# A change to a kernel

A Trainium2 kernel in raw Bass. Each change is traced through the code before it is run; then its result is given, and at the end why.

## The inputs

From the reference program:

~~~python
D_MODEL = 1024
BATCH = 1
SEQ = 256
DEPTH = 1
DEC_BATCH = 8
DEC_SEQ = 4
PAST_LEN = 256
PAGE_SIZE = 128
HEAD_DIM = 64
N_HEADS_MOBA = D_MODEL // (2 * HEAD_DIM)
N_HEADS_WIN = D_MODEL // (2 * HEAD_DIM)
MOBA_BLOCK = 256
MOBA_TOPK = 3
Q_CHUNK = 128
WIN_PATTERNS = ((128, 1), (512, 4), (2048, 16))
WIN_MAX = 2048
BAND_Q = 128
N_EXPERTS = 32
TOP_K = 4
D_EXPERT = D_MODEL
SWIGLU_LIMIT = 7.0
SWIGLU_ALPHA = 1.702
LN_EPS = 1e-5
RMS_EPS = 1e-6
ATTN_SCALE = HEAD_DIM ** -0.5
DN_ALPHA = (2 * DEPTH) ** 0.25
DN_BETA = (8 * DEPTH) ** -0.25
kernel_name = 'hybrid_moba_longnet_moe_step'
~~~

The reference program's inputs, by name, type and shape:

~~~text
x_prompt: float32 [1, 256, 1024]
x_sample: float32 [8, 4, 1024]
cache_k_moba: float32 [1, 20, 128, 8, 64]
cache_v_moba: float32 [1, 20, 128, 8, 64]
state_k_win: float32 [1, 8, 256, 8, 64]
state_v_win: float32 [1, 8, 256, 8, 64]
page_table: int32 [8, 2]
w_in: float32 [1, 1024, 3072]
gn_moba: float32 [1, 512]
gn_win: float32 [1, 512]
w_out: float32 [1, 1024, 1024]
ln1_g: float32 [1, 1024]
ln1_b: float32 [1, 1024]
w_router: float32 [1, 1024, 32]
b_router: float32 [1, 32]
w_gate_up: float32 [1, 32, 1024, 2048]
b_gate_up: float32 [1, 32, 2048]
w_down: float32 [1, 32, 1024, 1024]
b_down: float32 [1, 32, 1024]
ln2_g: float32 [1, 1024]
ln2_b: float32 [1, 1024]
~~~

## The kernel

This version passes the check below. Parts that the changes do not touch are left out, as marked.

~~~python
from contextlib import ExitStack
import numpy as np
import concourse.bass as bass
from concourse import mybir
F32 = mybir.dt.float32
I32 = mybir.dt.int32
U32 = mybir.dt.uint32
ALU = mybir.AluOpType
ACT = mybir.ActivationFunctionType
AXX = mybir.AxisListType.X
D = 1024
KC = D // 128
SEQ = 256
DB, DS = 8, 4
NS = DB * DS
T = SEQ + NS
TILES = ((0, 128), (128, 128), (256, NS))
H, HD = 8, 64
G = 512
PAST = 256
PAGE = 128
E, TOPK = 32, 4
PAIRS = E // 2
SLOTS = 64
CHUNKS = -(-T // SLOTS)
PATTERNS = ((128, 1), (512, 4), (2048, 16))
ALPHA = 2.0 ** 0.25
SCALE = HD ** -0.5
LN_EPS, RMS_EPS = 1e-5, 1e-6
LIMIT, SWISH = 7.0, 1.702
NEG = -1e30
# ... lines 32 to 38 stand in the diff
C_HEAD = C_SEL + 2 * SLOTS
C_MEAN = C_HEAD + H
C_END = C_MEAN + 128
# ... lines 42 to 49 left out
def constant_tables():
    keep = np.zeros((128, C_END), np.float32)
# ... lines 52 to 79 left out
class Count:
    def __init__(self, sem):
        self.sem, self.n = sem, 0
    def on(self, ins, by=1):
        ins.then_inc(self.sem, by)
        self.n += by
        return self.n
def build_layer(nc, x_prompt, x_sample, cache_k, cache_v, state_k, state_v, page_table, w_in, gn_moba,
# ... lines 88 to 93 left out
    def place(name, shape, at=None, dt=F32):
        size = 4 * int(np.prod(shape[1:]))
        if at is None:
            at = cursor[0]
            cursor[0] += size + (-size) % 32
        assert at + size <= nc.sbuf_usable_end, (name, at + size - nc.sbuf_usable_end)
        return nc.alloc_sbuf_tensor_at(name, shape, dt, offset=at)
    keep = place("keep", [128, C_END])
    ident, tri, ones = keep[:, C_ID:C_ID + 128], keep[:, C_TRI:C_TRI + 128], keep[:, C_ONE:C_ONE + 128]
    hx = place("hx", [128, 3, D])
# ... lines 104 to 107 left out
    outT = place("outT", [128, KC, T], at=acc_at)
    otS = place("otS", [128, 4, HD], at=acc_at + 9216)
    sampM = place("sampM", [128, G], at=acc_at + 10240)
# ... lines 111 to 113 left out
    ln_g, ln_b = place("ln_g", [128, D]), place("ln_b", [128, D])
    idx_u = place("idx_u", [128, 3, 8], dt=U32)
    small = place("small", [128, 512])
    posm = place("posm", [128, 3, E])
# ... lines 118 to 120 left out
    share_at = cursor[0]
# ... lines 122 to 127 left out
    pick = place("pick", [128, 3, 2 * SLOTS])
# ... lines 129 to 134 left out
    top_at = cursor[0]
    xtok = place("xtok", [128, D])
    ln_gs, ln_bs = place("ln_gs", [128, 256]), place("ln_bs", [128, 256])
    wrt = place("wrt", [128, KC, E], at=share_at)
    brt = place("brt", [128, E], at=share_at + 1024)
# ... lines 140 to 148 stand in the diff
    headS = place("headS", [128, 2, 384])
    headPT = [place(f"headPT{i}", [128, 2, 384]) for i in range(2)]
# ... lines 151 to 154 left out
    at = [ring_at + 16384 * n for n in range(RING)]
# ... lines 156 to 164 left out
    kring = place("kring", [128, KRING, 2, G], at=at[5])
    wblk = place("wblk", [128, 3, KC, 256], at=at[6])
# ... lines 167 to 173 stand in the diff
    bank = [nc.alloc_psum_tensor(f"bank{i}", [128, 512], F32) for i in range(8)]
    names = """ident_in consts_in x_in0 x_in1 x_in2 pages_in w_in_landed0 w_in_landed1 w_in_landed2 wout_in0 wout_in1
        wout_in2 wout_in3 k_landed0 k_landed1 k_landed2 k_landed3 v_landed0 v_landed1 v_landed2 v_landed3 ln1_in
        router_in bdn_in ln2_in x_turned xT_even xT_odd projected proj_copied kv_turned vtok_ready kstage_ready
        k_stored0 k_stored1 gn_turned gn_ready head_scored head_summed head_maxed head_exped head_scaled probs_turned
        probs_copied head_mixed out_taken squared msq_done msq_taken msq_rooted outT_ready
# ... lines 180 to 187 stand in the diff
        y_ready mixed added y_varied y_rooted y_scaled y_centred y_gained hx_gained y_normed y_done y_moments y_shared
        sums_whole copies_out
        results_out dve_done pool_done dve_moe pass_added""".split()
    names += [f"half_in{u}" for u in range(10)]
    sems = {n: nc.alloc_semaphore(n) for n in names}
    S = type("Semaphores", (), sems)
# ... lines 194 to 198 left out
    k_stored = [sems[f"k_stored{i}"] for i in range(2)]
# ... lines 200 to 210 left out
    def columns(n):
        col[0] += n
        assert col[0] <= 512
        return col[0] - n
    c_max, c_sum, c_rec = columns(32), columns(32), columns(32)
    c_smax, c_ssum, c_srec, c_sssq = columns(4), columns(4), columns(4), columns(4)
    c_stat, c_mv = columns(36), columns(12)
# ... lines 218 to 223 stand in the diff
        return ap.unsqueeze(2).broadcast_to([ap.shape[0], ap.shape[1], n])
    key_jobs = [(m // 8, m // 4 % 2, m % 4) for m in range(16)]
    BLOCKS = [(g, kind, half) for g in range(2) for kind, half in ((0, 0), (1, 0), (0, 1), (1, 1), (2, 0), (2, 1))]
# ... lines 227 to 248 left out
        return max([p for p in range(n) if mix_bank(p) == mix_bank(n)], default=None)
    def jobs_to(table, slot):
# ... lines 251 to 257 stand in the diff
    assert 2 * UNITS % RING == 0
    ROUNDS = 2 * UNITS // RING
# ... lines 260 to 265 left out
    def skip(eng, sem, i, n, first=0):
        eng.wait_ge(sem, i * n + first)
        eng.sem_inc(sem, n)
    def further_passes(eng, more, none, first=lambda: None, last=lambda: None, otherwise=lambda: None):
        eng.wait_ge(S.route_ready, 1)
# ... lines 271 to 289 left out
    def _(sp):
        for t, (t0, n) in enumerate(TILES):
# ... lines 292 to 334 left out
        for slot in range(1, SLOTS_P):
# ... lines 336 to 346 left out
        def load_unit(p, odd, u, to=None, sem=None):
# ... lines 348 to 383 left out
        sp.dma_start(ln_g[:, :], ln1_g[0:1, :].broadcast_to([128, D])).then_inc(S.ln1_in, 16)
        sp.dma_start(ln_b[:, :], ln1_b[0:1, :].broadcast_to([128, D])).then_inc(S.ln1_in, 16)
# ... lines 386 to 400 left out
        for b in range(2):
            sp.wait_ge(k_stored[b], K_STORED[b])
        for u in range(4, 6):
            load_unit(0, 0, u)
# ... lines 405 to 412 stand in the diff
            r, c = slice(NS * q, NS * q + NS), slice(256 * q, 256 * q + 256)
            sp.dma_start(ln_gs[r, :], ln2_g[0:1, c].broadcast_to([NS, 256])).then_inc(S.ln2_in, 16)
            sp.dma_start(ln_bs[r, :], ln2_b[0:1, c].broadcast_to([NS, 256])).then_inc(S.ln2_in, 16)
# ... lines 416 to 468 left out
        for half in range(2):
# ... lines 470 to 476 left out
    def _(pool):
# ... lines 478 to 491 left out
        def store(g, kind, t, rows, sem):
            to_p, to_s = kv_out[g][kind]
            t0, n = TILES[t]
# ... lines 495 to 531 left out
        def add_bias(x, t, gained, done, nth):
            n = TILES[t][1]
            for half in range(2):
                c = slice(512 * half, 512 * half + 512)
                pool.wait_ge(gained, 2 * nth + half + 1)
                nc.gpsimd.tensor_tensor(x[0:n, t, c], x[0:n, t, c], ln_b[0:n, c], ALU.add).then_inc(done, 1)
# ... lines 538 to 543 stand in the diff
    def _(pe):
        def turn(out, in_):
            return nc.tensor.transpose(out, in_, ident[0:in_.shape[0], 0:in_.shape[0]])
        pe.wait_ge(S.ident_in, 16)
        for t, (t0, n) in enumerate(TILES):
# ... lines 549 to 582 left out
        def head_scores(n):
# ... lines 584 to 587 left out
            for part in range(2):
                for r in range(2):
                    rows = slice(64 * r, 64 * r + 64)
# ... lines 591 to 596 left out
        def turn_rows(i, slot):
            g, t = divmod(i, 3)
            t0, rows = TILES[t]
# ... lines 600 to 643 left out
        def samp_mix(q):
# ... lines 645 to 654 left out
            for c in range(3):
                for b4 in range(4):
                    p = slice(32 * b4, 32 * b4 + 32)
                    lhs = sampPT[:, q % 2, c, p] if c < 2 else sampPT[0:NS, q % 2, 2, p]
# ... lines 659 to 668 left out
        def head_mix(n):
# ... lines 670 to 680 left out
            for part in range(2):
                for r in range(2):
                    v = vtok[:, part, g, 64 * (2 * j + r):64 * (2 * j + r) + 64]
                    rows = slice(64 * r, 64 * r + 64)
# ... lines 685 to 689 left out
        def turn_samples(g):
            pe.wait_ge(S.outs_normed, g + 1)
            for n in range(2):
                turn(bank[4][0:64, 128 * n:128 * n + 128], otS[:, 2 * g + n, :]).then_inc(S.outs_turned, 1)
        def out_bank(t, half):
            return bank[5][NS * half:NS * half + NS, :] if t == 2 else bank[2 * t + half][:, :]
        def out_product(t, half, k):
            t0, rows = TILES[t]
            kw = {"tile_position": (0, NS * half)} if t == 2 else {}
            return nc.tensor.matmul(out_bank(t, half), outT[:, k, t0:t0 + rows], wout[:, k, 512 * half:512 * half + 512],
                                    start=(k == 0), stop=(k == KC - 1), **kw)
# ... lines 701 to 704 left out
        def out_part(step):
            if step == 24:
                pe.wait_ge(S.outT_ready, 1)
# ... lines 708 to 714 left out
                pe.wait_ge(S.probs_copied, 16)
                out_first(1, (0, 1))
# ... lines 717 to 722 stand in the diff
        for slot in range(STEPS):
            if slot < SLOTS_P:
                project(slot)
# ... lines 726 to 733 stand in the diff
                head_scores(SCORE[slot])
            if slot in KROWS:
# ... lines 736 to 743 left out
                samp_mix(SAMP_MIX[slot])
            if slot in TURN:
# ... lines 746 to 820 stand in the diff
        def add_biases():
            pe.wait_ge(S.combT_ready, 1)
            pe.wait_ge(S.bdn_in, 16)
            for j in range(4):
                t, half = divmod(j, 2)
                t0, rows = TILES[t]
                if j >= 2:
                    pe.wait_ge(S.added, j - 1)
                nc.tensor.matmul(bank[4 + half][0:rows, :], combT[:, t0:t0 + rows],
                                 bdn[:, 512 * half:512 * half + 512], start=True, stop=True).then_inc(S.spread_down, 1)
            pe.wait_ge(S.added, 3)
            for q in range(4):
# ... lines 833 to 835 left out
                ins = nc.tensor.matmul(bank[4][r, 256:512], combT[:, SEQ:T], bdn[:, c], start=True, stop=True,
                                       tile_position=(0, NS * q))
# ... lines 838 to 845 stand in the diff
                                           start=(t == 0), stop=(t == 2))
                ins.then_inc(S.gathered, 1)
        def turn_slots(i, a):
            pe.wait_ge(S.xtok_ready, i * 2 + 2)
            for k in range(4 * a, 4 * a + 4):
# ... lines 851 to 857 stand in the diff
                    w = first
                    pe.wait_ge(S.first_in, 16)
# ... lines 860 to 872 left out
        def turn_weights(i, copied_before):
            pe.wait_ge(S.picked, i * 2 + 2)
            pe.wait_ge(S.xtok_ready, copied_before)
# ... lines 876 to 878 left out
        def turn_act(i, copied_before, halves=(0, 1)):
            for a in halves:
                pe.wait_ge(S.act_ready, i * 4 + (2 * a + 2))
                if a == 0:
                    pe.wait_ge(S.xtok_ready, copied_before)
# ... lines 884 to 914 left out
        def combine(i):
            pe.wait_ge(S.y_ready, i * 2 + 2)
            pe.wait_ge(S.spread_ready, i + 1)
            for j in range(5):
                t, half = divmod(j, 2)
                t0, rows = TILES[t]
# ... lines 921 to 924 left out
                                           ybuf[:, 512 * half:512 * half + 512], start=True, stop=True)
                else:
# ... lines 927 to 934 stand in the diff
                for e in range(2):
                    ins = nc.tensor.matmul(bank[n][64 * e:64 * e + 64, :],
                                           keep[r, C_SEL + SLOTS * e:C_SEL + SLOTS * (e + 1)],
                                           bias_rows[r, :], start=True, stop=False, tile_position=(32 * n, 64 * e))
            ins.then_inc(S.bias_used, 1)
        def finish(i, m, odd, m_next, following=True):
# ... lines 941 to 943 left out
            down(i, m, odd, {0: lambda: turn_slots(i + 1, 0),
# ... lines 945 to 954 stand in the diff
            finish(m * 2 + 1, m, 1, m + 1)
# ... lines 956 to 976 left out
        def keep_sums(t, half, stop=False):
# ... lines 978 to 1036 left out
        def none(i, m, odd):
            for sem, n in ((S.gathered, 2), (S.slots_turned, 2), (S.bias_used, 1), (S.unit_used, UNITS - 2), (S.gate_up_done, 4),
# ... lines 1039 to 1052 left out
    def _(act):
        act.dma_start(ident, keep_table[:, C_ID:C_ID + 128]).then_inc(S.ident_in, 16)
# ... lines 1055 to 1060 stand in the diff
        for k in range(1, KC, 2):
            act.wait_ge(S.x_turned, k + 1)
            copy(xT[:, k, :], bank[k][:, 0:T]).then_inc(S.xT_odd, 1)
        act.dma_start(att[:, :], att_table[:, 0:A_END]).then_inc(S.att_in, 16)
        act.dma_start(blk64[:, :], att_table[:, A_END:A_END + 128]).then_inc(S.blk_in, 16)
        def k_rows(i):
            rows = TILES[i % 3][1]
            act.wait_ge(S.kv_turned, i + 1)
            if i >= 2:
                act.wait_ge(k_stored[i % 2], stored_after(i))
            copy(kstage[i % 2][0:rows, :], bank[5][0:rows, :]).then_inc(S.kstage_ready, 1)
# ... lines 1072 to 1076 left out
        def exponentials(n):
            for r in range(2):
                for t, cols in ((0, slice(256, 384)), (1, slice(0, 256))):
                    act.wait_ge(S.head_maxed, 4 * n + 2 * r + t + 1)
                    nc.scalar.activation(headS[:, r, cols], headS[:, r, cols], ACT.Exp, bias=s_(c_max + 4 * n + 2 * r + t),
                                         accum_out=s_(c_sum + 4 * n + 2 * r + t)).then_inc(S.head_exped, 1)
# ... lines 1083 to 1102 left out
        def root_samples(g):
            act.wait_ge(S.rms_summed, g + 1)
            nc.scalar.activation(s_(c_sssq + 2 * g, 2), s_(c_sssq + 2 * g, 2), ACT.Sqrt).then_inc(S.rms_rooted, 1)
        for slot in range(STEPS):
# ... lines 1107 to 1131 left out
            if slot == 19:
                root_means(4, slice(0, 4), 0)
# ... lines 1134 to 1141 stand in the diff
            act.wait_ge(varied, nth + 1)
            nc.scalar.activation(mv[:, 1:2], mv[:, 1:2], ACT.Sqrt).then_inc(rooted, 1)
        def normalise(x, t, scaled, centred, nth):
            n = TILES[t][1]
            mv = s_(c_mv + 4 * t, 4, slice(0, n))
            act.wait_ge(scaled, nth + 1)
            for half in range(2):
                c = slice(512 * half, 512 * half + 512)
                nc.scalar.activation(x[0:n, t, c], x[0:n, t, c], ACT.Identity, bias=mv[:, 2:3],
                                     scale=mv[:, 1:2]).then_inc(centred, 1)
        def copy_turned(nth):
            t0, rows = TILES[ORDER[nth]]
# ... lines 1154 to 1173 stand in the diff
                copy(xtok[:, 512 * a:512 * a + 512], bank[6 + a][:, :]).then_inc(S.xtok_ready, 1)
        def take_slots(i):
            for a in range(2):
                act.wait_ge(S.slots_turned, i * 2 + (a + 1))
                copy(xg[:, 4 * a:4 * a + 4, :], bank[7 - a][:, :].rearrange("p (k s) -> p k s", k=4)).then_inc(S.xg_ready, 1)
# ... lines 1179 to 1186 left out
        def take_turned(i, halves=(0, 1)):
            for a in halves:
                act.wait_ge(S.act_turned, i * 2 + (a + 1))
                copy(actT[:, 4 * a:4 * a + 4, :], bank[7 - a][:, :].rearrange("p (k s) -> p k s", k=4)).then_inc(
                    S.actT_ready, 1)
        def take_down(i):
# ... lines 1193 to 1200 stand in the diff
        def between_pairs(i):
            take_gathered(i + 1)
# ... lines 1203 to 1222 left out
        def none(i, m, odd):
            for sem, n in ((S.xtok_ready, 2), (S.xg_ready, 2), (S.sigmoided, 4), (S.spread_ready, 1), (S.actT_ready, 2), (S.y_ready, 2)):
# ... lines 1225 to 1235 left out
        mv = s_(c_mv, 4)
        for half in range(2):
# ... lines 1238 to 1242 left out
    def _(dve):
        step = Count(S.dve_done)
        def link(ins):
            dve.wait_ge(step.sem, step.on(ins))
        V = nc.vector
# ... lines 1248 to 1253 left out
        def v_rows(slot):
            b, t = divmod(slot, 2)
            g, _, half = BLOCKS[b]
# ... lines 1257 to 1318 left out
        def scale_out(nth, n, count):
            m = slice(n % 4, n % 4 + count)
            dve.wait_ge(S.msq_rooted, nth + 1)
            link(V.reciprocal(msq[:, m, :], msq[:, m, :]))
            V.tensor_tensor(outT[:, n:n + count, 0:SEQ], outT[:, n:n + count, 0:SEQ], msq[:, m, :],
                            ALU.mult).then_inc(S.outT_ready, 1)
        def samp_squares(g):
# ... lines 1326 to 1330 left out
            V.tensor_scalar(a, a, 1.0 / HD, RMS_EPS, ALU.mult, ALU.add).then_inc(S.rms_summed, 1)
        def samp_norm(g):
            o, a = otS[:, 2 * g:2 * g + 2, :], s_(c_sssq + 2 * g, 2)
            dve.wait_ge(S.rms_rooted, g + 1)
            link(V.reciprocal(a, a))
            V.tensor_tensor(o, o, spread_over(a, HD), ALU.mult).then_inc(S.outs_normed, 1)
        def samp_place(g):
            for quad in range(2):
                dve.wait_ge(S.outs_turned, 2 * g + 2)
                src = bank[4][0:64, 128 * quad:128 * quad + 128].rearrange("p (b j r q) -> p r j b q", b=4, j=4, r=2)
                for r in range(2):
                    dst = outT[64 * r:64 * r + 64, 4 * g:4 * g + 4, SEQ + 16 * quad:SEQ + 16 * quad + 16]
                    step.on(V.tensor_copy(dst.rearrange("p j (b q) -> p j b q", b=4), src[:, r]))
# ... lines 1344 to 1350 stand in the diff
                samp_scale(SAMP_TURN[slot])
            if slot < SLOTS_P and is_v(slot):
# ... lines 1353 to 1359 stand in the diff
                dve.wait_ge(S.gn_ready, 1)
            if slot in MSQ:
# ... lines 1362 to 1378 left out
            if slot == 19:
                samp_squares(0)
                scale_out(0, 0, 4)
                samp_norm(0)
            if slot == 20:
# ... lines 1384 to 1395 stand in the diff
            link(V.bn_aggr(mv[:, 0:2], s_(c_stat + 12 * t, 12, slice(0, n)).rearrange("p (a c) -> p a c", a=2)))
            V.tensor_scalar(mv[:, 1:2], mv[:, 1:2], LN_EPS, None, ALU.add).then_inc(varied, 1)
        def scales(t, nth, rooted, scaled):
            mv = s_(c_mv + 4 * t, 4, slice(0, TILES[t][1]))
            dve.wait_ge(rooted, nth + 1)
            link(V.reciprocal(mv[:, 1:2], mv[:, 1:2]))
            V.scalar_tensor_tensor(mv[:, 2:3], mv[:, 0:1], -1.0, mv[:, 1:2], ALU.mult, ALU.mult).then_inc(scaled, 1)
        def gain(x, t, nth, centred, gained):
            n = TILES[t][1]
            for half in range(2):
# ... lines 1406 to 1422 stand in the diff
        idx = s_(c_idx, 24).rearrange("p (t k) -> p t k", t=3)
        chosen, weighted = (rtmp[:, :, a * TOPK * E:(a + 1) * TOPK * E].rearrange("p t (k e) -> p t k e", k=TOPK)
                            for a in range(2))
        def choose(nth):
# ... lines 1427 to 1433 stand in the diff
            link(V.max_index(idx_u[:, t, :], top[:, t, :], lg[:, t, :]))
            link(V.tensor_copy(idx[:, t, :], idx_u[:, t, :]))
            link(V.tensor_tensor(chosen[:, t], keep[:, C_IOTA:C_IOTA + E].unsqueeze(1).broadcast_to([128, TOPK, E]),
                                 spread_over(idx[:, t, 0:TOPK], E), ALU.is_equal))
# ... lines 1438 to 1449 stand in the diff
            link(V.tensor_reduce(tot, expo, AXX, ALU.add))
            link(V.reciprocal(tot, tot))
# ... lines 1452 to 1454 left out
            dve.wait_ge(step.sem, step.n)
            for t in range(3):
                V.tensor_reduce(comb[:, t, :], weighted[:, t].rearrange("p k e -> p e k"), AXX,
                                ALU.add).then_inc(S.weights_ready, 1)
# ... lines 1459 to 1497 stand in the diff
                            posm[:, :, pair_of(p)].unsqueeze(3).broadcast_to(per_slot), ALU.is_equal).then_inc(S.picked, 1)
        def weigh_slots(i, p):
            dve.wait_ge(S.pickw_turned, i)
            dve.wait_ge(S.picked, i * 2 + 1)
            V.tensor_tensor(pickw4, pick4, comb[:, :, pair_of(p)].unsqueeze(3).broadcast_to(per_slot),
                            ALU.mult).then_inc(S.picked, 1)
        def swiglu(i, first=0, end=4):
            dve.wait_ge(S.act_turned, i * 2)
            for n in range(first, end + 1):
                if n < end:
# ... lines 1508 to 1513 left out
                    V.scalar_tensor_tensor(up[:, c], up[:, c], 1.0, gate[:, c], ALU.add, ALU.mult).then_inc(S.dve_moe, 1)
                if n > first:
# ... lines 1516 to 1518 left out
                    V.tensor_tensor(up[:, c], up[:, c], sig[:, c], ALU.mult).then_inc(S.act_ready, 1)
        def add_mixed(i):
            for j in range(5):
# ... lines 1522 to 1526 left out
                V.tensor_tensor(o, o, new, ALU.add).then_inc(S.added, 1)
        def start_sums():
            for j in range(4):
                t, half = divmod(j, 2)
                c = slice(512 * half, 512 * half + 512)
                dve.wait_ge(S.spread_down, j + 1)
                V.scalar_tensor_tensor(acc[:, t, c], hx[:, t, c], ALPHA, bank[4 + half][:, :],
                                       ALU.mult, ALU.add).then_inc(S.added, 1)
# ... lines 1535 to 1544 stand in the diff
        swiglu(0)
        with dve.Fori(0, PAIRS - 2) as i:
# ... lines 1547 to 1554 left out
        def more(i, p, c, m, odd):
# ... lines 1556 to 1560 left out
            dve.sem_inc(S.pass_added, 1)
        def none(i, m, odd):
            for sem, n in ((S.picked, 2), (S.clipped, 4), (S.dve_moe, 8), (S.act_ready, 4), (S.added, 5)):
                skip(dve, sem, i, n, 5 if sem is S.added else 0)
# ... lines 1565 to 1580 left out
        mv = [s_(c_mv + 4 * t, 4) for t in range(3)]
# ... lines 1582 to 1605 left out
        for half in range(2):
# ... lines 1607 to 1615 left out
        for half in range(2):
# ... lines 1617 to 1640 left out
~~~

## The check

Each version is built for the chip and then run in the instruction-level simulator with its race detector on. The run must end, and the outputs must be finite and agree with the reference within bounds. A version can fail by a data race, a semaphore race, a deadlock, NaN or inf, wrong values, a read of memory that it has not written, or a refusal by the build. The simulator fills memory that was never written with NaN and refuses most reads of bytes that still belong to an earlier tile. The race detector takes semaphore waits and drains, with what follows from them, as order. Queue order serves between TensorE's matmuls and transposes, except in the row-tile case below; on another engine it does not order a compute instruction's write after an earlier compute instruction's read, whatever the distance. It also counts as data races, when nothing orders them, two engines on one PSUM bank and 32-partition quadrant, reads included; two matmuls from different row tiles of one tiling mode into one bank and quadrant; and two Pool instructions in which different Q7 cores both read or both write the same 16 partitions, the cores being counted from each operand's start partition. A wait on an engine's compute instruction covers its earlier compute instructions. Most reads of SBUF or PSUM bytes last written under another tensor's name are refused, padding included.

## Change 1, to the kernel above

~~~diff
--- before.py
+++ after.py
@@ -32,7 +32,7 @@
 UNITS = 12
 RING = 8
 KRING, KTURNED = 4, 6
-ORDER = (0, 2, 1)
+ORDER = (2, 0, 1)
 SLOPES = [2.0 ** (-8.0 * (h + 1) / H) for h in range(H)]
 C_ID, C_TRI, C_ONE, C_IOTA = 0, 128, 256, 384
 C_SEL = C_IOTA + CHUNKS * SLOTS
@@ -140,9 +140,9 @@
     mask3 = place("mask3", [128, 3, E], at=share_at + 1152)
     lg = place("lg", [128, 3, E], at=share_at + 1536)
     page_sb = place("page_sb", [1, 16], at=share_at + 1920, dt=I32)
-    gn_rows = place("gn_rows", [KC, 128], at=share_at + 1984)
-    gnT = place("gnT", [128, KC], at=share_at + 2496)
-    blk64 = place("blk64", [128, 128], at=share_at + 2560)
+    gn_rows = place("gn_rows", [3 * KC, 128], at=share_at + 1984)
+    gnT = place("gnT", [128, 3 * KC], at=share_at + 2496)
+    blk64 = place("blk64", [128, 128], at=share_at + 2592)
     cursor[0] = share_at + 4096
     att = place("att", [128, A_END])
     headB = place("headB", [128, 2, 384])
@@ -167,7 +167,7 @@
     wout = place("wout", [128, KC, D], at=at[6])
     cursor[0] = top_at
     msq = place("msq", [128, 4, SEQ])
-    upper = place("upper", [NS, 512], at=top_at)
+    upper = place("upper", [NS, 512], at=top_at + 4096)
     headPT.append(place("headPT3", [128, 2, 384]))
     sampS = place("sampS", [128, SW])
     sampP = place("sampP", [128, SW])
@@ -180,8 +180,9 @@
         keys_turned keys_copied_act keys_copied_dve samp_scored samp_summed samp_maxed samp_exped samp_scaled
         samp_turned samp_copied samp_mixed samp_taken qblk_ready rms_summed rms_rooted outs_normed
         outs_turned outT_scaled attended hx_varied hx_scaled hx_rooted upper_ready hx_centred
-        hx_ready hx_last hx_turned hxT_ready routed logits_used expo_ready masks_ready
-        weights_ready counted comb_turned combT_ready spread_down route_ready unit0 unit1 unit2 unit3 unit4
+        hx_ready hx_last hx_raw hx_halved hx_turned hxT_ready router_folded router_summed routed logits_read logits_used
+        expo_ready masks_ready placed first_picked
+        weights_ready comb_turned combT_ready spread_down route_ready unit0 unit1 unit2 unit3 unit4
         unit5 unit6 unit7 unit_used first_in att_in blk_in gn_in bias_in bias_used picked gathered xtok_ready
         slots_turned xg_ready
         gate_up_done clipped sigmoided act_ready act_turned actT_ready pickw_turned spread_ready down_done
@@ -218,6 +219,7 @@
     c_top, c_diff, c_exp, c_tot, c_idx = columns(24), columns(12), columns(12), columns(3), columns(24)
     c_cnt = columns(20)
     c_junk = columns(64)
+    c_folded, c_consts = columns(2 * E), columns(2 * E)
     def s_(c, n=1, rows=slice(0, 128)):
         return small[rows, c:c + n]
     def spread_over(ap, n):
@@ -251,7 +253,7 @@
         return sum(s < slot for s in table)
     def stored_after(i):
         return 16 * sum(DB if n == 5 else 1 for n in range(i % 2, i, 2))
-    LOGIT_BANK = (7, 0, 1)
+    TURN_BANKS = ((4, 6), (4, 6), (6, 7))
     K_STORED = (3 * 16, (2 + DB) * 16)
     def pair_of(p):
         return slice(2 * p, 2 * p + 2) if isinstance(p, int) else bass.ds(p * 2, 2)
@@ -405,8 +407,8 @@
         sp.wait_ge(S.attended, 5)
         for u in range(7, 9):
             load_unit(0, 0, u)
-        sp.wait_ge(S.hx_ready, 4)
-        sp.wait_ge(S.hx_last, 2)
+        sp.wait_ge(S.hx_ready, 5)
+        sp.wait_ge(S.hx_last, 1)
         sp.dma_start(ln_g[:, :], ln2_g[0:1, :].broadcast_to([128, D])).then_inc(S.ln2_in, 16)
         sp.dma_start(ln_b[:, :], ln2_b[0:1, :].broadcast_to([128, D])).then_inc(S.ln2_in, 16)
         for q in range(4):
@@ -538,6 +540,11 @@
         pool.wait_ge(S.ln1_in, 32)
         for nth in range(2):
             add_bias(hx, ORDER[nth], S.hx_gained, S.hx_ready, nth)
+        low = hx[:, ORDER[2], 0:512]
+        pool.wait_ge(S.hx_centred, 5)
+        nc.gpsimd.tensor_tensor(low, low, ln_g[:, 0:512], ALU.mult).then_inc(S.hx_halved, 1)
+        pool.wait_ge(S.hx_halved, 1)
+        nc.gpsimd.tensor_tensor(low, low, ln_b[:, 0:512], ALU.add).then_inc(S.hx_ready, 1)
         pool.wait_ge(S.ln2_in, 160)
         add_bias(acc, 0, S.y_gained, S.y_normed, 0)
     @block.tensor
@@ -717,6 +724,10 @@
             if step == 27:
                 out_first(1, (2, 3))
             if step == 28:
+                pe.wait_ge(S.router_folded, 1)
+                pe.wait_ge(S.samp_taken, 4)
+                nc.tensor.matmul(bank[7][:, 0:2 * E], ones, s_(c_folded, 2 * E), start=True,
+                                 stop=True).then_inc(S.router_summed, 1)
                 pe.wait_ge(S.outT_scaled, 1)
                 pe.wait_ge(S.kstage_ready, 6)
                 out_first(2, range(4))
@@ -726,8 +737,8 @@
             else:
                 out_part(slot)
             if slot == 1:
-                pe.wait_ge(S.gn_in, 32)
-                turn(bank[7][:, 0:KC], gn_rows[:, :]).then_inc(S.gn_turned, 1)
+                pe.wait_ge(S.gn_in, 64)
+                turn(bank[7][:, 0:3 * KC], gn_rows[:, :]).then_inc(S.gn_turned, 1)
             if slot in MSQ:
                 mean_squares(MSQ[slot])
             if slot in SCORE:
@@ -746,75 +757,104 @@
                 head_turn(TURN[slot])
             if slot in MIX:
                 head_mix(MIX[slot])
-            if slot in (20, 28):
+            if slot in (20, 27):
                 turn_samples(0 if slot == 20 else 1)
-        def turn_hx(nth):
+        def turn_hx(nth, a):
             t = ORDER[nth]
             rows = TILES[t][1]
-            for a in range(2):
-                if nth < 2:
-                    pe.wait_ge(S.hx_ready, 2 * nth + a + 1)
-                else:
-                    pe.wait_ge(S.hx_last, a + 1)
-                if nth:
-                    pe.wait_ge(S.hxT_ready, 2 * nth)
-                for k in range(4 * a, 4 * a + 4):
-                    ins = turn(bank[4 + 2 * a][:, 128 * (k % 4):128 * (k % 4) + rows], hx[0:rows, t, 128 * k:128 * k + 128])
-                ins.then_inc(S.hx_turned, 1)
+            out = bank[TURN_BANKS[nth][a]]
+            pe.wait_ge(S.hx_raw, 2 * nth + a + 1)
+            if nth:
+                pe.wait_ge(S.hxT_ready, 2 * nth)
+            for k in range(4 * a, 4 * a + 4):
+                ins = turn(out[:, 128 * (k % 4):128 * (k % 4) + rows], hx[0:rows, t, 128 * k:128 * k + 128])
+            ins.then_inc(S.hx_turned, 1)
         def logits_product(nth):
             t = ORDER[nth]
             t0, rows = TILES[t]
-            if nth == 0:
-                pe.wait_ge(S.router_in, 32)
+            pe.wait_ge(S.logits_read, nth)
             for k in range(KC):
                 if k % 4 == 0:
                     pe.wait_ge(S.hxT_ready, 2 * nth + k // 4 + 1)
-                ins = nc.tensor.matmul(bank[LOGIT_BANK[nth]][0:rows, 0:E], outT[:, k, t0:t0 + rows], wrt[:, k, :],
+                ins = nc.tensor.matmul(bank[5][0:rows, E * nth:E * nth + E], outT[:, k, t0:t0 + rows], wrt[:, k, :],
                                        start=(k == 0), stop=(k == KC - 1))
             ins.then_inc(S.routed, 1)
-        def keep_warm(n, tiles_done):
-            pe.wait_ge(S.hx_varied, tiles_done)
-            for _ in range(n):
-                nc.tensor.matmul(bank[5][:, :], ident, keep[:, 0:512], start=True, stop=True)
+        few, first_tile, last_tile = mask3[0:NS, 2, :], mask3[:, 0, :], mask3[:, 1, :]
+        def place_early():
+            pe.wait_ge(S.masks_ready, 2)
+            pe.wait_ge(S.hxT_ready, 4)
+            out = bank[4]
+            nc.tensor.matmul(out[:, 0:E], ones[0:NS, :], few, start=True, stop=False)
+            nc.tensor.matmul(out[0:NS, E:2 * E], tri[0:NS, 0:NS], few, start=False, stop=False)
+            nc.tensor.matmul(out[:, 0:E], tri, first_tile, start=False, stop=True).then_inc(S.placed, 1)
+        def place_last():
+            out = bank[5]
+            pe.wait_ge(S.logits_read, 3)
+            for n, rows in ((0, 128), (1, 32)):
+                at = out[0:rows, E * n:E * n + E]
+                nc.tensor.matmul(at, ones[0:NS, 0:rows], few, start=(n == 0), stop=False)
+                nc.tensor.matmul(at, ones[:, 0:rows], first_tile, start=False, stop=False)
+            pe.wait_ge(S.masks_ready, 3)
+            nc.tensor.matmul(out[0:32, E:2 * E], ones[:, 0:32], last_tile, start=False, stop=False)
+            nc.tensor.matmul(out[:, 0:E], tri, last_tile, start=False, stop=True).then_inc(S.placed, 1)
+        def gather_first(nth):
+            t = ORDER[nth]
+            rows = TILES[t][1]
+            if nth == 0:
+                pe.wait_ge(S.first_picked, 1)
+            if nth < 2:
+                pe.wait_ge(S.hx_ready, 2 * nth + 2)
+            else:
+                pe.wait_ge(S.picked, 1)
+            for k in range(KC):
+                if nth == 2 and k == 0:
+                    pe.wait_ge(S.hx_ready, 5)
+                if nth == 2 and k == 4:
+                    pe.wait_ge(S.hx_last, 1)
+                ins = nc.tensor.matmul(bank[7 - k // 4][:, 128 * (k % 4):128 * (k % 4) + 128],
+                                       hx[0:rows, t, 128 * k:128 * k + 128], pick[0:rows, t, :],
+                                       start=(nth == 0 and k % 4 == 0), stop=(nth == 2))
+                if nth == 2 and k < 2:
+                    ins.then_inc(S.gathered, 1)
+                if nth == 2 and k % 4 == 3:
+                    ins.then_inc(S.slots_turned, 1)
         pe.wait_ge(wout_in[2], 16)
         pe.wait_ge(wout_in[3], 16)
-        pe.wait_ge(S.outT_ready, 3)
-        for half in range(2):
-            for k in range(4, KC):
-                ins = out_product(0, half, k)
-            ins.then_inc(S.attended, 1)
         pe.wait_ge(S.outT_scaled, 2)
         for k in range(4, KC):
             for half in range(2):
                 ins = out_product(2, half, k)
         ins.then_inc(S.attended, 1)
-        for k in range(4, KC):
+        pe.wait_ge(S.outT_ready, 2)
+        for half in range(2):
+            for k in (4, 5):
+                out_product(0, half, k)
+        turn_hx(0, 0)
+        turn_hx(0, 1)
+        pe.wait_ge(S.outT_ready, 3)
+        for half in range(2):
+            for k in (6, 7):
+                ins = out_product(0, half, k)
+            ins.then_inc(S.attended, 1)
+        logits_product(0)
+        for k in (4, 5):
+            out_product(1, 0, k)
+        turn_hx(1, 0)
+        turn_hx(1, 1)
+        for k in (6, 7):
             ins = out_product(1, 0, k)
         ins.then_inc(S.attended, 1)
-        turn_hx(0)
+        logits_product(1)
         for k in range(4, KC):
             ins = out_product(1, 1, k)
         ins.then_inc(S.attended, 1)
-        logits_product(0)
-        turn_hx(1)
-        logits_product(1)
-        keep_warm(5, 2)
-        turn_hx(2)
+        turn_hx(2, 0)
+        place_early()
+        turn_hx(2, 1)
         logits_product(2)
-        keep_warm(3, 3)
-        pe.wait_ge(S.masks_ready, 3)
-        for t, (t0, rows) in enumerate(TILES):
-            for s in range(t + 1):
-                r = TILES[s][1]
-                lhs = (tri if s == t else ones)[0:r, 0:rows]
-                nc.tensor.matmul(bank[3][0:rows, E * t:E * t + E], lhs, mask3[0:r, s, :], start=(s == 0), stop=(s == t))
-        for s in range(3):
-            r = TILES[s][1]
-            ins = nc.tensor.matmul(bank[3][0:32, 3 * E:4 * E], ones[0:r, 0:32], mask3[0:r, s, :], start=(s == 0), stop=(s == 2))
-        ins.then_inc(S.counted, 1)
-        keep_warm(1, 3)
         def turn_comb():
             pe.wait_ge(S.weights_ready, 3)
+            pe.wait_ge(S.route_ready, 1)
             for t, (t0, rows) in enumerate(TILES):
                 ins = turn(bank[4][0:E, t0:t0 + rows], comb[0:rows, t, :])
             ins.then_inc(S.comb_turned, 1)
@@ -838,8 +878,7 @@
             ins.then_inc(S.spread_down, 1)
         def gather(i, turned_before):
             pe.wait_ge(S.picked, i * 2 + 1)
-            if turned_before is not None:
-                pe.wait_ge(S.actT_ready, turned_before)
+            pe.wait_ge(S.actT_ready, turned_before)
             for a in range(2):
                 for t, (t0, rows) in enumerate(TILES):
                     ins = nc.tensor.matmul(bank[6 + a][:, :], pick[0:rows, t, :], hx[0:rows, t, 512 * a:512 * a + 512],
@@ -851,7 +890,10 @@
                 ins = turn(bank[7 - a][:, 128 * (k % 4):128 * (k % 4) + 128], xtok[:, 128 * k:128 * k + 128])
             ins.then_inc(S.slots_turned, 1)
         def gate_up(i, m, odd, between={}):
-            begin_gate_up(i)
+            if isinstance(i, int) and i == 0:
+                pe.wait_ge(S.xg_ready, 2)
+            else:
+                begin_gate_up(i)
             for k in range(KC):
                 w = ring[slot_of(odd, k)]
                 if isinstance(i, int) and i == 0 and k == 0:
@@ -927,8 +969,11 @@
                     ins = mix_samples(bank[4], True)
                 ins.then_inc(S.mixed, 1)
         def begin_gate_up(i):
-            pe.wait_ge(S.xg_ready, i * 2 + 2)
-            pe.wait_ge(S.act_ready, i * 4)
+            if isinstance(i, int) and i == 0:
+                pe.wait_ge(S.hx_raw, 6)
+            else:
+                pe.wait_ge(S.xg_ready, i * 2 + 2)
+                pe.wait_ge(S.act_ready, i * 4)
             pe.wait_ge(S.bias_in, i * 64 + 64)
             for n in range(4):
                 r = slice(32 * n, 32 * n + 2)
@@ -945,10 +990,10 @@
                              1: lambda: (pe.wait_ge(S.actT_ready, i * 2 + 2), turn_slots(i + 1, 1))})
             if following:
                 gate_up(i + 1, m_next, 1 - odd, {3: lambda: combine(i)})
-        gather(0, None)
-        turn_slots(0, 0)
-        turn_slots(0, 1)
-        pe.wait_ge(S.route_ready, 1)
+        begin_gate_up(0)
+        place_last()
+        for nth in range(3):
+            gather_first(nth)
         gate_up(0, 0, 0, {1: turn_comb, 3: add_biases})
         with pe.Fori(0, PAIRS // 2 - 1) as m:
             finish(m * 2, m, 0, m)
@@ -1055,6 +1100,8 @@
         act.dma_start(page_sb[:, :], page_table.rearrange("b j -> (b j)").unsqueeze(0)).then_inc(S.pages_in, 16)
         act.dma_start(gn_rows[0:4, :], gn_moba.rearrange("a (k p) -> (a k) p", p=128)).then_inc(S.gn_in, 16)
         act.dma_start(gn_rows[4:8, :], gn_win.rearrange("a (k p) -> (a k) p", p=128)).then_inc(S.gn_in, 16)
+        act.dma_start(gn_rows[8:16, :], ln1_g.rearrange("a (k p) -> (a k) p", p=128)).then_inc(S.gn_in, 16)
+        act.dma_start(gn_rows[16:24, :], ln1_b.rearrange("a (k p) -> (a k) p", p=128)).then_inc(S.gn_in, 16)
         act.dma_start(keep[:, C_TRI:C_END], keep_table[:, C_TRI:C_END]).then_inc(S.consts_in, 16)
         def copy(out, in_, **kw):
             return nc.scalar.activation(out, in_, ACT.Copy, **kw)
@@ -1134,8 +1181,8 @@
                 root_samples(0)
             if slot == 26:
                 root_means(6, slice(0, 2), 1)
+                root_samples(1)
             if slot == 27:
-                root_samples(1)
                 root_means(8, slice(2, 4), 2)
         def root(t, varied, rooted, nth):
             mv = s_(c_mv + 4 * t, 4, slice(0, TILES[t][1]))
@@ -1154,20 +1201,20 @@
             for a in range(2):
                 act.wait_ge(S.hx_turned, 2 * nth + a + 1)
                 copy(outT[:, 4 * a:4 * a + 4, t0:t0 + rows],
-                     bank[4 + 2 * a][:, :].rearrange("p (k c) -> p k c", k=4)[:, :, 0:rows]).then_inc(S.hxT_ready, 1)
-        root(ORDER[0], S.hx_varied, S.hx_rooted, 0)
-        normalise(hx, ORDER[0], S.hx_scaled, S.hx_centred, 0)
-        act.wait_ge(S.attended, 3)
-        act.wait_ge(S.outT_ready, 3)
+                     bank[TURN_BANKS[nth][a]][:, :].rearrange("p (k c) -> p k c", k=4)[:, :, 0:rows]).then_inc(
+                         S.hxT_ready, 1)
+        act.wait_ge(S.attended, 1)
         copy(upper[:, :], bank[5][NS:2 * NS, :]).then_inc(S.upper_ready, 1)
-        root(ORDER[1], S.hx_varied, S.hx_rooted, 1)
-        normalise(hx, ORDER[1], S.hx_scaled, S.hx_centred, 1)
-        copy_turned(0)
+        for nth in range(2):
+            root(ORDER[nth], S.hx_varied, S.hx_rooted, nth)
+            copy_turned(nth)
+            normalise(hx, ORDER[nth], S.hx_scaled, S.hx_centred, nth)
+        copy_turned(2)
         root(ORDER[2], S.hx_varied, S.hx_rooted, 2)
-        copy_turned(1)
-        copy_turned(2)
-        act.wait_ge(S.logits_used, 3)
-        nc.scalar.activation(s_(c_exp, 12), s_(c_diff, 12), ACT.Exp).then_inc(S.expo_ready, 1)
+        normalise(hx, ORDER[2], S.hx_scaled, S.hx_centred, 2)
+        def take_exponents():
+            act.wait_ge(S.logits_used, 3)
+            nc.scalar.activation(s_(c_exp, 12), s_(c_diff, 12), ACT.Exp).then_inc(S.expo_ready, 1)
         def take_gathered(i):
             for a in range(2):
                 act.wait_ge(S.gathered, i * 2 + (a + 1))
@@ -1193,8 +1240,9 @@
             act.wait_ge(S.down_done, i + 1)
             for half in range(2):
                 copy(ybuf[:, 512 * half:512 * half + 512], bank[4 + half][:, :]).then_inc(S.y_ready, 1)
-        take_gathered(0)
+        act.sem_inc(S.xtok_ready, 2)
         take_slots(0)
+        take_exponents()
         act.wait_ge(S.comb_turned, 1)
         copy(combT[:, :], bank[4][0:E, 0:T]).then_inc(S.combT_ready, 1)
         sigmoids(0)
@@ -1344,7 +1392,18 @@
             dve.wait_ge(step.sem, step.n)
             o = outT[:, 4 * g:4 * g + 4, SEQ:T]
             V.tensor_tensor(o, o, spread_over(gnT[:, 4 * g:4 * g + 4], NS), ALU.mult).then_inc(S.outT_scaled, 1)
+        def fold_router():
+            dve.wait_ge(S.router_in, 32)
+            by_k = [128, KC, E]
+            biased = sampM[:, 0:KC * E].rearrange("p (k e) -> p k e", k=KC)
+            link(V.tensor_tensor(biased, wrt[:, :, :], gnT[:, 2 * KC:3 * KC].unsqueeze(2).broadcast_to(by_k), ALU.mult))
+            link(V.tensor_tensor(wrt[:, :, :], wrt[:, :, :], gnT[:, KC:2 * KC].unsqueeze(2).broadcast_to(by_k), ALU.mult))
+            link(V.tensor_reduce(s_(c_folded + E, E), biased.rearrange("p k e -> p e k"), AXX, ALU.add))
+            V.tensor_reduce(s_(c_folded, E), wrt[:, :, :].rearrange("p k e -> p e k"), AXX, ALU.add).then_inc(
+                S.router_folded, 1)
         for slot in range(STEPS):
+            if slot == 27:
+                samp_norm(1)
             if slot in TURN:
                 head_scale(TURN[slot])
             if slot in SAMP_TURN:
@@ -1353,7 +1412,7 @@
                 v_rows(slot)
             if slot == 1:
                 dve.wait_ge(S.gn_turned, 1)
-                V.tensor_copy(gnT[:, :], bank[7][:, 0:KC]).then_inc(S.gn_ready, 1)
+                V.tensor_copy(gnT[:, :], bank[7][:, 0:3 * KC]).then_inc(S.gn_ready, 1)
             if slot == 4:
                 dve.wait_ge(S.consts_in, 16)
                 dve.wait_ge(S.att_in, 16)
@@ -1384,12 +1443,12 @@
                 samp_place(0)
             if slot == 26:
                 samp_squares(1)
+            if slot == 25:
+                fold_router()
             if slot == 27:
+                samp_place(1)
                 scale_out(1, 4, 2)
-                samp_norm(1)
                 scale_out(2, 6, 2)
-            if slot == 28:
-                samp_place(1)
         def variance(t, varied):
             n = TILES[t][1]
             mv = s_(c_mv + 4 * t, 4, slice(0, n))
@@ -1406,17 +1465,30 @@
                 c = slice(512 * half, 512 * half + 512)
                 dve.wait_ge(centred, 2 * nth + half + 1)
                 V.tensor_tensor(x[0:n, t, c], x[0:n, t, c], ln_g[0:n, c], ALU.mult).then_inc(gained, 1)
-        def statistics(nth, halves=(0, 1)):
+        def raw_sum(nth, half):
             t = ORDER[nth]
             n = TILES[t][1]
-            for half in halves:
-                dve.wait_ge(S.attended, (1 + half, 4 + half, 3)[t])
-                if t == 2 and half == 1:
-                    dve.wait_ge(S.upper_ready, 1)
-                c = slice(512 * half, 512 * half + 512)
-                o = bank[2 * t + half][:, :] if t < 2 else (bank[5][0:NS, :], upper[:, :])[half]
-                link(V.scalar_tensor_tensor(hx[0:n, t, c], hx[0:n, t, c], ALPHA, o, ALU.mult, ALU.add))
-                link(V.bn_stats(s_(c_stat + 12 * t + 6 * half, 6, slice(0, n)), hx[0:n, t, c]))
+            dve.wait_ge(S.attended, (2 + half, 4 + half, 1)[t])
+            if t == 2 and half == 1:
+                dve.wait_ge(S.upper_ready, 1)
+            c = slice(512 * half, 512 * half + 512)
+            o = bank[2 * t + half][:, :] if t < 2 else (bank[5][0:NS, :], upper[:, :])[half]
+            V.scalar_tensor_tensor(hx[0:n, t, c], hx[0:n, t, c], ALPHA, o, ALU.mult, ALU.add).then_inc(S.hx_raw, 1)
+        def moments(nth, half):
+            t = ORDER[nth]
+            n = TILES[t][1]
+            dve.wait_ge(S.hx_raw, 2 * nth + half + 1)
+            link(V.bn_stats(s_(c_stat + 12 * t + 6 * half, 6, slice(0, n)), hx[0:n, t, 512 * half:512 * half + 512]))
+        def router_consts():
+            dve.wait_ge(S.router_summed, 1)
+            link(V.tensor_copy(s_(c_consts, E), bank[7][:, 0:E]))
+            link(V.tensor_tensor(s_(c_consts + E, E), bank[7][:, E:2 * E], brt[:, :], ALU.add))
+        def shift_logits(nth):
+            t = ORDER[nth]
+            r = slice(0, TILES[t][1])
+            dve.wait_ge(S.hx_scaled, nth + 1)
+            link(V.scalar_tensor_tensor(lg[r, t, :], s_(c_consts, E, r), s_(c_mv + 4 * t + 2, 1, r),
+                                        s_(c_consts + E, E, r), ALU.mult, ALU.add))
         top = s_(c_top, 24).rearrange("p (t k) -> p t k", t=3)
         diff = s_(c_diff, 12).rearrange("p (t k) -> p t k", t=3)
         expo = s_(c_exp, 12).rearrange("p (t k) -> p t k", t=3)
@@ -1427,7 +1499,9 @@
             t = ORDER[nth]
             n = TILES[t][1]
             dve.wait_ge(S.routed, nth + 1)
-            link(V.tensor_tensor(lg[0:n, t, :], bank[LOGIT_BANK[nth]][0:n, 0:E], brt[0:n, :], ALU.add))
+            V.scalar_tensor_tensor(lg[0:n, t, :], bank[5][0:n, E * nth:E * nth + E], s_(c_mv + 4 * t + 1, 1, slice(0, n)),
+                                   lg[0:n, t, :], ALU.mult, ALU.add).then_inc(S.logits_read, 1)
+            dve.wait_ge(S.logits_read, nth + 1)
             link(V.max(top[:, t, :], lg[:, t, :]))
             V.tensor_tensor(diff[:, t, :], top[:, t, 0:TOPK], top[:, t, 0:1].broadcast_to([128, TOPK]),
                             ALU.subtract).then_inc(S.logits_used, 1)
@@ -1438,12 +1512,20 @@
             V.tensor_reduce(mask3[:, t, :], chosen[:, t].rearrange("p k e -> p e k"), AXX, ALU.add).then_inc(S.masks_ready, 1)
             dve.wait_ge(S.masks_ready, nth + 1)
             link(V.tensor_scalar(posm[0:n, t, :], mask3[0:n, t, :], -4096.0, 4096.0, ALU.mult, ALU.add))
-        def slot_numbers():
-            dve.wait_ge(S.counted, 1)
-            places = bank[3][:, 0:2 * E].rearrange("p (t e) -> p t e", t=2)
-            step.on(V.tensor_tensor(posm[:, 0:2, :], posm[:, 0:2, :], places, ALU.add))
-            step.on(V.tensor_tensor(posm[0:NS, 2, :], posm[0:NS, 2, :], bank[3][0:NS, 2 * E:3 * E], ALU.add))
+        def early_slots():
+            dve.wait_ge(S.placed, 1)
+            step.on(V.tensor_tensor(posm[:, 0, :], posm[:, 0, :], bank[4][:, 0:E], ALU.add))
+            step.on(V.tensor_tensor(posm[0:NS, 2, :], posm[0:NS, 2, :], bank[4][0:NS, E:2 * E], ALU.add))
             dve.wait_ge(step.sem, step.n)
+            V.tensor_tensor(pick4[:, 0:3:2], iota[:, 0:SLOTS].unsqueeze(1).unsqueeze(1).broadcast_to([128, 2, 2, SLOTS]),
+                            posm[:, 0:3:2, 0:2].unsqueeze(3).broadcast_to([128, 2, 2, SLOTS]),
+                            ALU.is_equal).then_inc(S.first_picked, 1)
+        def last_slots():
+            dve.wait_ge(S.placed, 2)
+            link(V.tensor_tensor(posm[:, 1, :], posm[:, 1, :], bank[5][:, 0:E], ALU.add))
+            V.tensor_tensor(pick4[:, 1], iota[:, 0:SLOTS].unsqueeze(1).broadcast_to([128, 2, SLOTS]),
+                            posm[:, 1, 0:2].unsqueeze(2).broadcast_to([128, 2, SLOTS]),
+                            ALU.is_equal).then_inc(S.picked, 1)
         def weights():
             tot = s_(c_tot, 3)
             dve.wait_ge(S.expo_ready, 1)
@@ -1459,39 +1541,56 @@
             dve.wait_ge(S.weights_ready, 3)
         def largest_counts():
             cnt = s_(c_cnt, 17, slice(0, 1))
-            link(V.tensor_reduce(cnt[:, 0:16], bank[3][0:1, 3 * E:4 * E].rearrange("p (a b) -> p a b", b=2), AXX, ALU.max))
+            link(V.tensor_reduce(cnt[:, 0:16], bank[5][0:1, E:2 * E].rearrange("p (a b) -> p a b", b=2), AXX, ALU.max))
             link(V.tensor_reduce(cnt[:, 16:17], cnt[:, 0:16], AXX, ALU.max))
             V.tensor_copy(counts[0:1, 0:17], cnt).then_inc(S.route_ready, 1)
-        link(V.memset(lg[:, 2, :], 0.0))
-        dve.wait_ge(S.ln1_in, 32)
-        dve.wait_ge(S.router_in, 32)
-        statistics(0)
-        variance(ORDER[0], S.hx_varied)
-        scales(ORDER[0], 0, S.hx_rooted, S.hx_scaled)
-        statistics(1)
-        variance(ORDER[1], S.hx_varied)
-        gain(hx, ORDER[0], 0, S.hx_centred, S.hx_gained)
-        scales(ORDER[1], 1, S.hx_rooted, S.hx_scaled)
-        statistics(2, (0,))
-        gain(hx, ORDER[1], 1, S.hx_centred, S.hx_gained)
-        statistics(2, (1,))
-        variance(ORDER[2], S.hx_varied)
-        mv = s_(c_mv + 4, 4)
-        dve.wait_ge(S.hx_rooted, 3)
-        link(V.reciprocal(mv[:, 1:2], mv[:, 1:2]))
-        for half in range(2):
-            c = slice(512 * half, 512 * half + 512)
-            link(V.scalar_tensor_tensor(hx[:, 1, c], hx[:, 1, c], mv[:, 0:1], ln_g[:, c], ALU.subtract, ALU.mult))
-            V.scalar_tensor_tensor(hx[:, 1, c], hx[:, 1, c], mv[:, 1:2], ln_b[:, c], ALU.mult, ALU.add).then_inc(S.hx_last, 1)
-        choose(0)
-        choose(1)
-        choose(2)
-        slot_numbers()
         iota = keep[:, C_IOTA:C_SEL]
         per_slot = [128, 3, 2, SLOTS]
         pick4, pickw4 = (a[:, :, :].rearrange("p t (e s) -> p t e s", e=2) for a in (pick, pickw))
+        def last_half(op):
+            c = slice(512, 1024)
+            if op is ALU.mult:
+                dve.wait_ge(S.hx_centred, 6)
+                link(V.tensor_tensor(hx[:, 1, c], hx[:, 1, c], ln_g[:, c], op))
+            else:
+                V.tensor_tensor(hx[:, 1, c], hx[:, 1, c], ln_b[:, c], op).then_inc(S.hx_last, 1)
+        link(V.memset(lg[:, 2, :], 0.0))
+        router_consts()
+        raw_sum(0, 0)
+        raw_sum(0, 1)
+        moments(0, 0)
+        moments(0, 1)
+        variance(ORDER[0], S.hx_varied)
+        raw_sum(1, 0)
+        moments(1, 0)
+        scales(ORDER[0], 0, S.hx_rooted, S.hx_scaled)
+        shift_logits(0)
+        raw_sum(1, 1)
+        moments(1, 1)
+        variance(ORDER[1], S.hx_varied)
+        dve.wait_ge(S.ln1_in, 32)
+        gain(hx, ORDER[0], 0, S.hx_centred, S.hx_gained)
+        choose(0)
+        scales(ORDER[1], 1, S.hx_rooted, S.hx_scaled)
+        shift_logits(1)
+        raw_sum(2, 0)
+        moments(2, 0)
+        gain(hx, ORDER[1], 1, S.hx_centred, S.hx_gained)
+        choose(1)
+        raw_sum(2, 1)
+        moments(2, 1)
+        variance(ORDER[2], S.hx_varied)
+        early_slots()
+        scales(ORDER[2], 2, S.hx_rooted, S.hx_scaled)
+        shift_logits(2)
+        choose(2)
+        last_half(ALU.mult)
+        last_slots()
+        last_half(ALU.add)
         def pick_slots(i, p, c):
             dve.wait_ge(S.gathered, i * 2)
+            if isinstance(i, int) and i == 1:
+                dve.wait_ge(S.slots_turned, 2)
             dve.wait_ge(S.picked, i * 2)
             slots = iota[:, bass.ds(c * SLOTS, SLOTS)] if not isinstance(c, int) else iota[:, c * SLOTS:(c + 1) * SLOTS]
             V.tensor_tensor(pick4, slots.unsqueeze(1).unsqueeze(1).broadcast_to(per_slot),
@@ -1535,10 +1634,9 @@
             dve.wait_ge(S.spread_down, 5)
             link(V.tensor_scalar(acc_s[:, :], bank[4][:, 0:256], ALPHA, None, ALU.mult))
             V.tensor_tensor(acc_s[:, :], acc_s[:, :], bank[4][:, 256:512], ALU.add).then_inc(S.added, 1)
-        dve.wait_ge(k_stored[1], K_STORED[1])
-        pick_slots(0, 0, 0)
         largest_counts()
         weights()
+        dve.wait_ge(k_stored[1], K_STORED[1])
         weigh_slots(0, 0)
         pick_slots(1, 1, 0)
         start_sums()
~~~

### Trace

1. Hunks in order.
- ORDER becomes (2,0,1).
- gn_rows grows to 24 rows, gnT to 24 columns, and blk64 moves to +2592.
- upper moves to top_at+4096.
- New semaphores are hx_raw, hx_halved, router_folded, router_summed, logits_read, placed and first_picked. `counted` goes.
- small gains 128 columns. LOGIT_BANK is replaced by TURN_BANKS.
- SP's gates become hx_ready 5 and hx_last 1.
- Pool finishes the low half of tile 1.
- PE gains a router sum in bank 7, raw turns in 4/6/7, logits in bank 5, placements in 4 and 5, and gather_first in 7/6.
- begin_gate_up(0) is issued early.
- ACT loads ln1 rows, turns before normalising, drops take_gathered(0), adds 2 to xtok_ready, and takes exponents later.
- DVE gains fold_router, raw_sum, moments, shift_logits, early_slots and last_slots. samp_norm(1) and samp_place(1) move. The k_stored[1] wait moves.

2. Space. gn_rows spans 1984..2496, gnT 96 bytes to 2592, and blk64 512 bytes to 3104, below 4096. Columns: 96+16+48+75+20+64+128 = 447, under 512.

3. Does upper still touch msq? msq takes 4096 bytes from top_at, so upper starts after it and the dropped outT_ready 3 wait is not needed for it. upper now lies in headPT3 (3072 bytes). Its PE readers precede the tile 2 product, and ACT waits `attended, 1`. ln_gs and ln_bs overlay upper. SP loads them after hx_last 1, which follows `raw_sum(0, 1)` on DVE. Ordered.

4. Constants. gn_in gets four DMAs, 64, and PE waits 64. The transpose is [24,128] to bank7[:,0:24] and DVE copies 24 columns. Columns 8:16 are ln1_g, 16:24 ln1_b, the slices fold_router uses.

5. Folded algebra. Router sums over partitions give consts = sum(gW) and sum(bW)+brt. shift_logits forms consts*mv[2]+second with mv[2] = -mean*rstd. choose adds bank5*mv[1]. That is the logit of the normalised row. One PSUM input each, and all starts are partition 0.

6. fold_router scratches in sampM at slot 25. Is sampM still live? Its users are in left-out lines, so this stays open. Within the function every dependent pair has link, and PE reads wrt after router_folded 1.

7. Bank 7 at step 28. PE waits samp_taken 4. router_consts reads it before raw_sum(0,0), and the next writer, turn_hx(2,1), waits hx_raw 6. Ordered.

8. Attended numbers by hand: tile 2 gives 1, tile 0 halves 2 and 3, tile 1 halves 4 and 5. raw_sum waits `(2 + half, 4 + half, 1)[t]`. They match. For tile 0, k=4,5 need outT_ready 2 and k=6,7 need 3.

9. First trip, t=2. raw_sum makes hx_raw 1 and 2, the second after upper_ready. turn_hx(0) writes banks 4 and 6. ACT copies to outT columns 256:288, then normalises in place after hx_scaled 1, which follows moments. So both raw readers, PE and DVE, finish before the overwrite. logits_product(0) opens bank 5 after hxT_ready 1, which follows hx_raw 1 and hx_turned 1. Is upper's bank 5 read covered? PE issued turn_hx(0,1), which waited hx_raw 2, before it. Closed.

10. Middle trip, t=0. turn_hx(1) waits hx_raw 3/4 and hxT_ready 2. DVE needs hx_rooted 1 and hx_centred 1,2, the latter of which ACT gives after hx_turned 2, already produced. No cycle. Its start clears bits in bank 5, but tile 2's logits are already read.

11. Last trip, t=1. raw_sum(2,0) precedes choose(1), so turn_hx(2,0) gets hx_raw 5, then place_early gets masks_ready 2 and hxT_ready 4. turn_hx(2,1) needs hx_raw 6 after choose(1), with attended 5 given already. early_slots needs placed 1, already issued. choose(2) needs routed 3, which needs logits_read 2. Consistent.

12. Placement accumulation. Bank 4: start on out[:,0:E] clears four quadrants, columns E:2E then overwrite on clear bits, and tri adds to 0:E. The Trainium skill's PSUM page gives this rule for groups that share a bank × quadrant: `first_mm` on the first matmul issued there only, and disjoint columns. Bank 5 does the same with n==0. Tokens are numbered few, tile 0, tile 1, uniformly, and row 0 of E:2E holds the full counts.

13. gather_first. Start occurs only at nth 0, k=0 and k=4; the other column blocks overwrite and nth 1 adds. Lhs rows 32,128,128. k 0..3 go to bank 7 and 4..7 to bank 6, as take_slots reads `bank[7 - a]`. Earlier ACT reads of 6 and 7 are covered by hxT_ready 6. slots_turned reaches 2, gathered 2. gathered comes early at k=0,1, but `dve.wait_ge(S.slots_turned, 2)` guards the pick overwrite.

14. Tile 1 affine. Pool waits centred 5, multiplies, waits hx_halved 1, then makes hx_ready 5. DVE waits centred 6, links the multiply, and gives hx_last 1. SP's reload of ln_g and ln_b waits both. PE waits 5 before k=0 and 1 before k=4.

15. begin_gate_up(0) writes banks 0..3 after hx_raw 6, when all four have been read. It also waits bias_in 64 before place_last. Could SP hold that load behind hx_last 1, which itself needs placed 2? That would be a deadlock. The bias load is in left-out lines, so no cycle is shown.

16. Pair 0 counters. xtok_ready gets 2 by sem_inc before any ACT copy adds to it. picked: last_slots 1, weigh_slots 2, pick_slots(1) 3. weigh_slots waits picked 1, covering early_slots as well. ACT takes slots before exponents; slots need hx_last, which DVE gives before waiting expo_ready. Closed.

17. turn_comb writes bank 4 after weights_ready 3 and route_ready. largest_counts reads bank 5 before weights, so add_biases on bank 5 is ordered through combT_ready.

18. k_stored[1] formerly stood before the first pick write; now pick is written before it and pickw after. Does pick overlap kstage[1]? The placement of kstage is left out, so no race is shown.

19. samp_norm(1) at slot 27 waits rms_rooted 2. ACT supplies it at slot 26 after samp_squares(1) at DVE slot 26. samp_place(1) then waits outs_turned 4 from PE slot 27. The order holds in the printed lines.

20. Weighing. The printed lines order every new access and complete each count. The riskiest new access is the in-place normalise over raw hx. `copy_turned(nth)` before `normalise`, with its hx_scaled wait, closes it. The unseen bias load, pick placement and sampM use leave risk of a deadlock or race. The forecast is a pass.

Verdict before the run: it passes the check (chance of passing: 66 in 100).

### Result

The version failed with a data race.

~~~text
RaceCondition: Single-core race (core 0)
WRITE(pick_73) without proper synchronization with prior op READ(kstage1_100) that updates k_stored1 to 48, but this WRITE only waited on k_stored1 >= 32. The prior op is SDMA packets on SWDGE queue 0 (qPoolDynamic) engines 0,1,2,3 (#34 on engine 0).
Prior Instruction I-1439 :  PL DMACopy wait:S[kstage_ready]>=6 out=[dt.float32@out_8_set+131072:[[512, 4], [1, 512]]] in=[dt.float32@kstage1_100_set:[[512, 4], [1, 512]]] queue=qPoolDynamic mode=Copy oob_is_err=True cce_op=AluOpType.bypass single_packet=False ant_dge_precooked=False  update:S[k_stored1]+=16
Current Instruction I-5117 : DVE TensorTensor wait:S[dve_done]>=107 out=[dt.float32@pick_73_set:[[384, 128], [256, 2], [1, 128]]] in=[dt.float32@keep_49_set+384:[[968, 128], [0, 2], [0, 2], [1, 64]], dt.float32@posm_62_set:[[96, 128], [64, 2], [1, 2], [0, 64]]] op=AluOpType.is_equal  update:S[first_picked]++1
~~~

## Why change 1 failed

Another version passed the same check. Against the failing version:

~~~diff
--- before.py
+++ after.py
@@ -813,7 +813,7 @@
                     pe.wait_ge(S.hx_last, 1)
                 ins = nc.tensor.matmul(bank[7 - k // 4][:, 128 * (k % 4):128 * (k % 4) + 128],
                                        hx[0:rows, t, 128 * k:128 * k + 128], pick[0:rows, t, :],
-                                       start=(nth == 0 and k % 4 == 0), stop=(nth == 2))
+                                       start=(nth == 0 and k % 4 == 0), stop=(nth == 2 and k % 4 == 3))
                 if nth == 2 and k < 2:
                     ins.then_inc(S.gathered, 1)
                 if nth == 2 and k % 4 == 3:
@@ -1580,6 +1580,7 @@
         raw_sum(2, 1)
         moments(2, 1)
         variance(ORDER[2], S.hx_varied)
+        dve.wait_ge(k_stored[1], K_STORED[1])
         early_slots()
         scales(ORDER[2], 2, S.hx_rooted, S.hx_scaled)
         shift_logits(2)
@@ -1636,7 +1637,6 @@
             V.tensor_tensor(acc_s[:, :], acc_s[:, :], bank[4][:, 256:512], ALU.add).then_inc(S.added, 1)
         largest_counts()
         weights()
-        dve.wait_ge(k_stored[1], K_STORED[1])
         weigh_slots(0, 0)
         pick_slots(1, 1, 0)
         start_sums()
~~~

The message names the pair: the DVE `is_equal` in `early_slots`, which writes `pick` and increments `first_picked`, against a Pool-queue DMA still reading `kstage1`. Their bytes overlap by the message; the placement of `kstage` is not printed.

The arithmetic is printed. `stored_after(5)` is 16 × 2 = 32, so ACT had waited for 32 before refilling `kstage[1]`. That refill raises `kstage_ready` to 6, and the DB = 8 sample stores follow, the first taking `k_stored1` to 48. `K_STORED[1]` is (2 + 8) × 16 = 160. PE waits only `kstage_ready, 6`, which proves the refill and not the stores. DVE therefore inherits just 32, likely through `attended`.

Before the change, `dve.wait_ge(k_stored[1], K_STORED[1])` stood directly before `pick_slots(0, 0, 0)`. The change moves the first `pick` writes into `early_slots` and `last_slots` but leaves the wait behind, before `weigh_slots(0, 0)`. The repair puts it before `early_slots()` and deletes the late copy. This cures the fault, since all ten stores must have landed. The passing version also narrows the `stop` flag in `gather_first`; the message reports nothing there, and that flag adds no wait between DVE and the DMA.

The deciding rule, from the message and the DMA page of the Trainium skill, is that only the full completion count shows a DMA has finished. On a chip, a late DMA could store pick bits into the K output. Nothing excludes that; not run.

The trace in hindsight. Step 18 went wrong. It saw that "formerly stood before the first pick write; now pick is written before it", then closed with "The placement of kstage is left out, so no race is shown." Step 20 claimed that "The printed lines order every new access", which is false for the `pick` write in `early_slots`, and carried that into a forecast of a pass.

The printed code offered more. In the passing kernel the wait stands immediately before `pick_slots(0, 0, 0)`, whose output is `pick4`, so its evident purpose is to protect `pick`. Step 18 never asked what else gives DVE 160. Counting would have shown that `stored_after(5)` gives 32, that the `kstage_ready, 6` wait adds no store completion, and that SP's own `sp.wait_ge(k_stored[b], K_STORED[b])` orders DVE only through a later SP load that DVE depends on. Where SP issues some of those loads is left out, but the message's count of 32 shows that no such chain reached DVE before `early_slots`.

Recounting the 447 columns, the 3104 bytes and the `attended` numbers finds them right. Step 6 left `sampM` open; the message says nothing of it.

To carry over. When a change moves the first write of a buffer earlier, list the waits that stood directly before the old first write and find which line gives each one's full count before the new write; for a DMA still reading shared bytes, a wait for the fill of its source does not cover the DMA.
